# A change to a kernel

A Trainium2 kernel in raw Bass. Each change is traced through the code before it is run; then its result is given, and at the end why.

## The inputs

From the reference program:

~~~python
D_MODEL = 2048
BATCH = 1
SEQ = 256
DEPTH = 1
DEC_BATCH = 8
DEC_SEQ = 1
PAST_LEN = 2048
PAGE_SIZE = 128
N_QK_HEADS = 16
N_V_HEADS = 32
HEAD_K = 128
HEAD_V = 128
KEY_DIM = N_QK_HEADS * HEAD_K
VAL_DIM = N_V_HEADS * HEAD_V
QKV_DIM = 2 * KEY_DIM + VAL_DIM
QKV_CONV = 4
CHUNK = 64
SC_DIM = D_MODEL
SC_CONV = 3
D_FF = ((8 * D_MODEL // 3 + 255) // 256) * 256
PLE_DIM = 256
EPS = 1e-6
IN_SIZES = (KEY_DIM, KEY_DIM, VAL_DIM, VAL_DIM, N_V_HEADS, N_V_HEADS,
            SC_DIM, SC_DIM, SC_DIM, D_MODEL, D_MODEL)
IN_DIM = sum(IN_SIZES)
IN_SPLITS = tuple(int(s) for s in np.cumsum(IN_SIZES)[:-1])
kernel_name = "hybrid_gdn_shortconv_decode_step"
_drawn_inputs = setup_inputs
def setup_inputs(seed: int = 0) -> dict:
    key = jax.random.key(seed)
    ks = jax.random.split(key, 32)
    f32 = jnp.float32
    def nrm(k, shape, scale):
        return jax.random.normal(k, shape, f32) * scale
    def gain(k, shape):
        return 1.0 + 0.02 * jax.random.normal(k, shape, f32)
    return {
        "x_prompt": nrm(ks[0], (BATCH, SEQ, D_MODEL), 1.0),
        "x_sample": nrm(ks[1], (DEC_BATCH, DEC_SEQ, D_MODEL), 1.0),
        "state_gdn": nrm(ks[2], (DEPTH, DEC_BATCH, N_V_HEADS, HEAD_K, HEAD_V), 0.05),
        "state_qkv_conv": nrm(ks[3], (DEPTH, DEC_BATCH, QKV_CONV - 1, QKV_DIM), 1.0),
        "state_short_conv": nrm(ks[4], (DEPTH, DEC_BATCH, SC_CONV - 1, SC_DIM), 1.0),
        "p_prompt": nrm(ks[5], (DEPTH, BATCH, SEQ, PLE_DIM), 1.0),
        "p_sample": nrm(ks[6], (DEPTH, DEC_BATCH, DEC_SEQ, PLE_DIM), 1.0),
        "attn_norm": gain(ks[7], (DEPTH, D_MODEL)),
        "w_in": nrm(ks[8], (DEPTH, D_MODEL, IN_DIM), D_MODEL ** -0.5),
        "qkv_conv_w": nrm(ks[9], (DEPTH, QKV_CONV, QKV_DIM), QKV_CONV ** -0.5),
        "a_log": jnp.log(jax.random.uniform(ks[10], (DEPTH, N_V_HEADS), f32, 1.0, 16.0)),
        "dt_bias": nrm(ks[11], (DEPTH, N_V_HEADS), 0.1),
        "gdn_norm": gain(ks[12], (DEPTH, HEAD_V)),
        "w_gdn_out": nrm(ks[13], (DEPTH, VAL_DIM, D_MODEL), VAL_DIM ** -0.5),
        "sconv_w": nrm(ks[14], (DEPTH, SC_CONV, SC_DIM), SC_CONV ** -0.5),
        "w_sconv_out": nrm(ks[15], (DEPTH, SC_DIM, D_MODEL), SC_DIM ** -0.5),
        "w_o": nrm(ks[16], (DEPTH, D_MODEL, D_MODEL), D_MODEL ** -0.5),
        "ffn_norm": gain(ks[17], (DEPTH, D_MODEL)),
        "w_ffn_gate": nrm(ks[18], (DEPTH, D_MODEL, D_FF), D_MODEL ** -0.5),
        "w_ffn_up": nrm(ks[19], (DEPTH, D_MODEL, D_FF), D_MODEL ** -0.5),
        "w_ffn_down": nrm(ks[20], (DEPTH, D_FF, D_MODEL), D_FF ** -0.5),
        "ple_norm": gain(ks[21], (DEPTH, D_MODEL)),
        "w_ple_gate": nrm(ks[22], (DEPTH, D_MODEL, D_MODEL), D_MODEL ** -0.5),
        "w_ple_proj": nrm(ks[23], (DEPTH, PLE_DIM, D_MODEL), PLE_DIM ** -0.5),
        "final_norm": gain(ks[24], (D_MODEL,)),
    }
def setup_inputs(seed=0):
    import zlib
    import numpy as np
    out = dict(_drawn_inputs(seed))
    spreads = {}
    factors = {'gdn_norm': 8.0, 'ffn_norm': 4.616, 'ple_norm': 8.0, 'final_norm': 2.832}
    for name, (base, spread) in spreads.items():
        noise = np.random.default_rng([zlib.crc32(name.encode()), seed]).standard_normal(out[name].shape)
        drawn = base * np.exp(spread * noise) if base else spread * noise
        out[name] = __import__('jax').numpy.asarray(drawn.astype(out[name].dtype))
    for name, factor in factors.items():
        out[name] = (out[name] * factor).astype(out[name].dtype)
    return out
~~~

## The kernel

This version passes the check below. Parts that the changes do not touch are left out, as marked.

~~~python
from contextlib import ExitStack
import concourse.bass as bass
from concourse import mybir
F32 = mybir.dt.float32
F32R = mybir.dt.float32r
I8 = mybir.dt.int8
ALU = mybir.AluOpType
ACT = mybir.ActivationFunctionType
ds = bass.ds
P = 128
COLS = 256
KT = 4
RAW = 4
SPLIT = 4
AHEAD = 3
CH = 128
# ... lines 17 to 20 left out
class Count:
    def __init__(self, sem):
        self.sem, self.base, self.k, self.it, self.per = sem, 0, 0, None, 0
# ... lines 24 to 28 left out
    def inc(self, ins):
        ins.then_inc(self.sem, 1)
        self.k += 1
        return ins
    def settle(self, eng):
        v = self.base + self.k
        eng.wait_ge(self.sem, v if self.it is None else self.it * self.per + v)
class Pair:
    def __init__(self, rows, col, kts, rhs, tiles=2, kind="", arg=0, kt0=0, xready=None):
        self.rows, self.col, self.kts, self.rhs, self.tiles = rows, col, kts, rhs, tiles
# ... lines 39 to 44 left out
def trunk(nc, I, O):
    D = I["w_in"].shape[1]
    T = I["x_prompt"].shape[1]
    NB = I["x_sample"].shape[0]
    N = T + NB
    DTL = D // P
    HV = I["state_gdn"].shape[2]
# ... lines 52 to 66 left out
    BLK = T // P
    NCH = T // CH
# ... lines 69 to 71 left out
    def at(name, shape, dt, offset):
        return nc.alloc_sbuf_tensor_at(name, list(shape), dt, offset=offset)
    def size(shape, dt):
        n = 1 if dt is I8 else 4
        for s in shape[1:]:
            n *= s
        return (n + 31) // 32 * 32
# ... lines 79 to 89 left out
    ident = new("ident", [P, P])
    ones = new("ones", [P, P])
    later = new("later", [P, CH])
    vec = new("vec", [P, 369])
# ... lines 94 to 98 left out
    regO = top[0]
# ... lines 100 to 113 left out
    S = new("S", [P, 4, P])
# ... lines 115 to 120 left out
    Gc = new("Gc", [32, T])
# ... lines 122 to 129 left out
    tokk = new("tokk", [P, 3, NCH, 4])
# ... lines 131 to 133 left out
    stg2 = scb
    cs = at("cs", [P, NCH, 4 * CH], F32, sv_at)
# ... lines 136 to 145 stand in the diff
    regS = regT + 8 * DTL * N
    chunkS = at("chunkS", [P, 2, 16, P], F32, regS)
    kqs = at("kqs", [P, HK, NB, 2], F32, regS + 16384)
    so = at("so", [P, 5, NB, HV], F32, regS)
    dTs = at("dTs", [P, 2, P], F32, regS + 8192)
    sq2 = at("sq2", [P, 2, 2 * HK, NB], F32, regT)
# ... lines 152 to 170 left out
    hT_d = nc.dram_tensor("h_scratch", [P, DTL * N], F32).ap()
# ... lines 172 to 176 left out
    with ctx:
        bank = [ctx.enter_context(nc.psum_tensor(f"bank{i}", [P, 512], F32)) for i in range(8)]
        def sem(name):
            return ctx.enter_context(nc.semaphore(name))
        raw_loaded = [sem(f"raw_loaded{i}") for i in range(RAW)]
        hi_ready, lo_ready, piece_used = sem("hi_ready"), sem("lo_ready"), sem("piece_used")
        pair_free = [sem("pair_free0"), sem("pair_free1")]
# ... lines 184 to 193 stand in the diff
        z_scaled = sem("z_scaled")
        conv_done, silu_done = sem("conv_done"), sem("silu_done")
        sconv_done, yb_ready = sem("sconv_done"), sem("yb_ready")
        st_in, st_turned, st_ready = sem("st_in"), sem("st_turned"), sem("st_ready")
        tails_turned, tails_staged, tails_stored = sem("tails_turned"), sem("tails_staged"), sem("tails_stored")
        sct_turned, sct_staged, sct_stored = sem("sct_turned"), sem("sct_staged"), sem("sct_stored")
        rows_left = sem("rows_left")
        g = {n: sem("g_" + n) for n in (
# ... lines 202 to 207 left out
        gate_scaled = sem("gate_scaled")
        s_in = [sem("s_in0"), sem("s_in1")]
        s_used, kq_ready, kq_sq, kq_sum, kq_rec, kq_root = (sem(n) for n in ("s_used", "kq_ready", "kq_sq", "kq_sum", "kq_rec", "kq_root"))
        kq_prod, kq_dot, d_ready, d_turned, d_rows, d_stored = (sem(n) for n in ("kq_prod", "kq_dot", "d_ready", "d_turned", "d_rows", "d_stored"))
        so_sq, so_sum, so_rec, so_root, so_done = (sem(n) for n in ("so_sq", "so_sum", "so_rec", "so_root", "so_done"))
        n_in = [sem("n_in0"), sem("n_in1")]
        n_scaled, n_done = sem("n_scaled"), sem("n_done")
        n_stored = [sem("n_stored0"), sem("n_stored1")]
# ... lines 216 to 221 left out
        out_stored, states_shifted = sem("out_stored"), sem("states_shifted")
# ... lines 223 to 254 left out
            Phase("first", 1, [mk(win, lambda it: A0, X, "ab", tiles=1, xr="attn")] + layer_pairs(const(0))),
# ... lines 256 to 283 left out
        for ph in phases:
# ... lines 285 to 334 left out
        DVE_STEP = {"cur": {0: ("exponents",), 5: ("lt",), 13: ("qn",), 16: ("qkt",), 26: ("mask",), 27: ("e0",),
                            28: ("ktok",), 29: ("u0",), 31: ("r",)},
                    "prev": {1: ("e1",), 3: ("u1",), 4: ("s2",), 9: ("o",)},
                    "first": {8: ("exponents",), 9: ("lt",)}}
        NORM = {"first": 0, "ffn0r": 1, "pgate": 2}
        SUMMED = ("wo", "down1")
        def turned_at(ph, j, lag):
            i = (j - lag) // 4
            return i if ph.name == "pgate" and j >= lag and (j - lag) % 4 == 0 and i < NPB - 1 else None
# ... lines 344 to 352 stand in the diff
                    kt = q.kt0
                    for n in q.kts:
                        p = ph.p0 + j
                        if p >= RAW:
                            sp.wait_ge(lo_ready, mul(it, ph.pieces, p - RAW + 1))
                        sp.dma_start(raw[:, p % RAW, 0:n, :], q.rows[:, kt:kt + n, ds(q.col(it), COLS)]).then_inc(raw_loaded[p % RAW], 16)
# ... lines 359 to 367 left out
            for q in range(4):
                c = slice(512 * q, 512 * q + 512)
                for b in range(BLK):
                    sp.wait_ge(y_out[b], q + 1)
                    sp.dma_start(yo[0, b * P:(b + 1) * P, c], yrow[:, b, c]).then_inc(out_stored, 16)
            sp.wait_ge(y_out[BLK], 1)
            sp.dma_start(O["y_sample"][:, 0, :], yrow[0:NB, BLK, :]).then_inc(out_stored, 16)
# ... lines 375 to 384 left out
        def _(pool):
# ... lines 386 to 403 left out
            for q in range(4):
                rows = unit[SB * q:SB * q + SB, :, :]
                mine.settle(pool)
                mine.inc(pool.affine_select(out=rows, in_=rows, compare_op=ALU.not_equal, fill=1.0, base=-q,
                                            pattern=[[-4, QC], [1, SB]], channel_multiplier=0))
            mine.settle(pool)
# ... lines 410 to 424 stand in the diff
                pool.dma_start(O["gdn_p"][0, 0, ds(4 * grp, 4), :, :].rearrange("h k v -> k h v"), S[:, :, :]).then_inc(g["stored"], 16)
            def finish(grp):
                pool.wait_ge(sct_staged, grp + 1)
                pool.sem_inc(pool_passed, 1)
                pool.dma_start(O["sc_p"][0, 0, :, ds(grp * COLS, COLS)], stg2[0:2, :, :].rearrange("p a b -> p (a b)")[:, 0:COLS]).then_inc(sct_stored, 16)
                pool.dma_start(O["sc_s"][0, :, 1, ds(grp * COLS, COLS)], stg2[2:10, :, :].rearrange("p a b -> p (a b)")[:, 0:COLS]).then_inc(sct_stored, 16)
# ... lines 431 to 433 left out
            def solve(grp):
                pool.wait_ge(g["blk_in"], grp * 64 + 64)
                pool.sem_inc(pool_passed, 1)
# ... lines 437 to 446 left out
            def decay_rows(grp):
                pool.dma_start(blk[:, :, :].rearrange("p a b -> p (a b)"),
                               G_d[ds(4 * grp, 4), :].rearrange("h t -> (h t)").partition_broadcast(P)).then_inc(g["gb"], 16)
# ... lines 450 to 463 left out
            def solution_out(grp):
# ... lines 465 to 469 left out
                pool.sem_inc(pool_passed, 1)
# ... lines 471 to 473 left out
            def tails_out(grp):
                pool.wait_ge(tails_staged, grp + 1)
                pool.sem_inc(pool_passed, 1)
                for i in range(8):
                    col = 2 * KEY + grp * 512 + i * P if i < 4 else grp * COLS + (i - 4) * P if i < 6 else KEY + grp * COLS + (i - 6) * P
                    pool.dma_start(O["qkv_p"][0, 0, :, ds(col, P)], stg[11 * i:11 * i + 3, :]).then_inc(tails_stored, 16)
                    pool.dma_start(O["qkv_s"][0, :, 2, ds(col, P)], stg[11 * i + 3:11 * i + 11, :]).then_inc(tails_stored, 16)
            def group(grp, first, last):
# ... lines 482 to 486 left out
                if not last:
                    decay_rows(grp + 1)
                tails_out(grp)
            pool.wait_ge(g_ready, 1)
# ... lines 491 to 497 stand in the diff
            finish_state(NG - 1)
# ... lines 499 to 503 left out
            def first_pass(b, c):
                pool.dma_start(chunkS[:, c, :, :], I["state_gdn"][0, b, 16 * c:16 * c + 16, :, :].rearrange("h k v -> k h v")).then_inc(s_in[c], 16)
            first_pass(0, 0)
            first_pass(0, 1)
            with pool.Fori(1, NB) as b:
                for c in range(2):
                    pool.wait_ge(s_used, 2 * b + c - 1)
                    pool.sem_inc(pool_passed, 1)
# ... lines 512 to 516 left out
            pool.wait_ge(xlo_ready, XR["mix"] + DTL)
            pool.dma_start(h[:, :, :].rearrange("p k t -> p (k t)"), hT_d).then_inc(h_in, 16)
# ... lines 519 to 546 left out
            pool.dma_start(prow[:, 0, :], I["p_prompt"][0, 0, 0:P, :]).then_inc(p_in, 16)
            pool.dma_start(prow[:, 1, :], I["p_prompt"][0, 0, P:2 * P, :]).then_inc(p_in, 16)
            pool.dma_start(prow[0:NB, 2, :], I["p_sample"][0, :, 0, :]).then_inc(p_in, 16)
            pool.memset(ssum[:, :, :], 1.0).then_inc(ssum_set, 1)
            squares_in(1)
            pool.dma_start(gain[:, :], I["final_norm"].partition_broadcast(P)).then_inc(gain_in, 16)
            pool.wait_ge(rstd_ready, 4)
            pool.wait_ge(y_gained, NPB)
            pool.tensor_tensor(yrow[0:NB, BLK, :], yrow[0:NB, BLK, :], rs[0:NB, BLK:BLK + 1].to_broadcast([NB, D]), ALU.mult).then_inc(y_out[BLK], 1)
        @block.tensor
        def _(pe):
# ... lines 558 to 569 stand in the diff
                mm(bank[4][:, 0:N], ones[:, :], acc[:, 1, :], False, True).then_inc(sum_ready, 1)
            def turn_out(i):
# ... lines 572 to 580 left out
            def gdn(slot, gr):
# ... lines 582 to 684 left out
                elif slot == "osum":
# ... lines 686 to 688 left out
                    mm(B[7][:, :], ones[:, :], PT[:, 1, :]).then_inc(g["osum"], 1)
                elif slot == "sct":
                    pe.wait_ge(sconv_done, gr + 1)
                    pe.wait_ge(g["kcopied"], min(gr + 2, NG))
                    for t in range(2):
                        m = pe.transpose(B[6][0:10, t * P:(t + 1) * P], tail[:, 8 + t, 0:10], ident[:, :])
                    m.then_inc(sct_turned, 1)
# ... lines 696 to 707 stand in the diff
                            src = q[:, c * CH:(c + 1) * CH]
                            pe.transpose(bank[7][:, n * 32:(n + 1) * 32], src, ident[0:32, 0:32])
                            n += 1
                    mm(bank[5][:, :], ones[0:32, :], dgs[:, 0:16, :].rearrange("p a b -> p (a b)"))
                    mm(bank[6][:, 0:32], ones[0:32, :], dgs[:, 16, :]).then_inc(tok_turned, 1)
                elif ph.name == "sb" and j == 1:
                    pe.wait_ge(kq_sq, 1)
                    mm(bank[5][:, 0:256], ones[:, :], sq2[:, 0, :, :].rearrange("p a b -> p (a b)")).then_inc(kq_sum, 1)
                elif ph.name == "sb" and j == 4:
                    pe.wait_ge(kq_prod, 1)
                    mm(bank[6][:, 0:HK * NB], ones[:, :], sq2[:, 0, 0:HK, :].rearrange("p a b -> p (a b)")).then_inc(kq_dot, 1)
# ... lines 719 to 727 left out
                elif ph.name == "yb0" and j == 2:
                    pe.wait_ge(d_ready, 1)
# ... lines 730 to 737 stand in the diff
                    turn_out(turned_at(ph, j, 6))
# ... lines 739 to 748 stand in the diff
                for n, u in enumerate(range(5 * batch, min(5 * batch + 5, DTL))):
                    m = pe.transpose(b[:, 96 * n:96 * n + 96], st_rows[:, u, :], ident[0:96, 0:96])
                if batch == 3:
                    for u in range(4):
                        m = pe.transpose(b[:, 96 + 64 * u:160 + 64 * u], sc_rows[:, u, :], ident[0:64, 0:64])
                m.then_inc(st_turned, 1)
            def body(ph, it):
                j = 0
                for qi, q in enumerate(ph.pairs):
# ... lines 758 to 762 left out
                    for m_ in q.kts:
# ... lines 764 to 776 left out
                        m.then_inc(piece_used, 1)
# ... lines 778 to 780 left out
            def work(when, ph, it):
                if when == "body":
# ... lines 783 to 801 stand in the diff
                        for b in range(BLK):
                            pe.transpose(bank[5 + k][:, b * P:(b + 1) * P], prow[:, b, k * P:(k + 1) * P], ident[:, :])
                        m = pe.transpose(bank[5 + k][:, T:N], prow[0:NB, BLK, k * P:(k + 1) * P], ident[0:NB, 0:NB])
# ... lines 805 to 808 left out
        def _(act):
            mine = Count(act_self)
            vw = I["qkv_conv_w"][0].rearrange("j (t p) -> (j t) p", p=P)
            act.dma_start(vrow[:, 0, :], vw[0:P]).then_inc(v_in, 16)
            act.dma_start(vrow[:, 1, :], vw[P:2 * P]).then_inc(v_in, 16)
            act.dma_start(vrow[0:48, 2, :], I["sconv_w"][0].rearrange("j (t p) -> (j t) p", p=P)).then_inc(v_in, 16)
            for n, name in enumerate(("attn_norm", "ffn_norm", "ple_norm")):
                act.dma_start(vrow[48 + 16 * n:64 + 16 * n, 2, :], I[name][0].rearrange("(t p) -> t p", p=P)).then_inc(v_in, 16)
# ... lines 817 to 824 stand in the diff
                    act.wait_ge(piece_used, cnt - SPLIT)
                act.activation(whi[:, at_ % SPLIT, :, :], raw[:, at_ % RAW, :, :], ACT.Copy).then_inc(hi_ready, 1)
            def split_ahead(ph, it, j):
                at_ = ph.p0 + j + AHEAD
# ... lines 829 to 831 left out
            def acc_square(ph, i):
# ... lines 833 to 837 left out
                act.activation(dst, h[:, 2 * i:2 * i + 2, :], ACT.Square).then_inc(acc_sq, 1)
            def out_squares(i):
# ... lines 840 to 843 left out
                for b in range(BLK + 1):
                    r = P if b < BLK else NB
                    act.activation(junk[0:r, b, c], bank[5 + b][0:r, 0:COLS], ACT.Square, accum_out=ssum[0:r, b, i:i + 1]).then_inc(y_squared, 1)
# ... lines 847 to 854 left out
            def gdn(slot, gr):
# ... lines 856 to 871 left out
                elif slot == "kcopy":
                    act.wait_ge(g["kk"], gr + 1)
                    for n in range(4):
                        m = act.activation(Tt[:, 0, n * P:(n + 1) * P], bank[6][:, n * P:(n + 1) * P], ACT.Square,
                                           accum_out=ksum[:, n // 2, n % 2:n % 2 + 1])
# ... lines 877 to 888 left out
                elif slot == "vcopy":
# ... lines 890 to 892 left out
                    for c in range(NCH):
                        for j in range(2):
                            m = act.activation(vTok[:, c, 2 * j:2 * j + 2, :].rearrange("p b c -> p (b c)"), bank[6 + c][:, 2 * j * P:(2 * j + 2) * P], ACT.Copy,
                                               scale=klen[:, c, j:j + 1])
# ... lines 897 to 909 left out
                elif slot == "osq":
                    act.wait_ge(g["o1"], gr + 1)
                    act.activation(vTok[:, 1, :, :].rearrange("p b c -> p (b c)"), bank[7][:, :], ACT.Copy)
                    act.activation(PT[:, 1, :], bank[7][:, :], ACT.Square).then_inc(g["osq"], 1)
                elif slot == "oroot":
                    act.wait_ge(g["osum"], gr + 1)
                    act.activation(PT[:, 0, :], bank[4][:, :], ACT.Ln, scale=1.0 / P, bias=eps[:, :])
                    act.activation(PT[:, 1, :], bank[7][:, :], ACT.Ln, scale=1.0 / P, bias=eps[:, :]).then_inc(g["olog"], 1)
                    act.wait_ge(g["olog"], gr + 1)
                    act.activation(PT[:, :, :], PT[:, :, :], ACT.Exp, scale=-0.5).then_inc(g["oroot"], 1)
                elif slot == "sct":
# ... lines 921 to 926 stand in the diff
                bk = bank[2 * par], bank[2 * par + 1]
                free = lambda m: m.then_inc(pair_free[par], 1)
                if q.kind == "ab":
# ... lines 930 to 936 stand in the diff
                    mine.settle(act)
# ... lines 938 to 950 stand in the diff
                        act.wait_ge(h_stored, 16)
# ... lines 952 to 992 left out
                elif q.kind == "pp":
                    act.wait_ge(piece_used, piece(ph, it, qi))
# ... lines 995 to 1004 left out
                    m.then_inc(pg_done, 1)
# ... lines 1006 to 1013 stand in the diff
                                       bank[5 + b % 3][:, 0:96 * nu].rearrange("p (u q r) -> p q u r", u=nu, q=4), ACT.Copy)
# ... lines 1015 to 1020 left out
                elif ph.name in ("ffn0r", "pproj") and j == 0:
# ... lines 1022 to 1029 stand in the diff
                elif ph.name == "sb" and j == 0:
                    act.wait_ge(g["o"], NG + 1)
                    act.activation(sq2[:, 0, :, :], smp[:, 0:2 * HK, :], ACT.Square).then_inc(kq_sq, 1)
# ... lines 1033 to 1035 left out
                elif ph.name == "yb0" and j == 2:
                    act.wait_ge(d_turned, 1)
                    act.activation(dTs[:, :, :].rearrange("p a b -> p (a b)"), bank[5][:, 0:2 * P], ACT.Copy).then_inc(d_rows, 1)
                    act.activation(so[:, 3, :, :], so[:, 2, :, :], ACT.Square).then_inc(so_sq, 1)
# ... lines 1040 to 1042 left out
                elif ph.name in ("ffn0s", "ffn1s") and j % 8 in (2, 3, 4, 5):
# ... lines 1044 to 1046 left out
                    for i in range(4 * quarter, 4 * quarter + 4):
                        m = act.activation(sS[:, s, i, :], sS[:, s, i, :], ACT.Copy,
                                           scale=bc[:, ds(it * 2 + (s + 1), 1), 16 * c + i:16 * c + i + 1].rearrange("p a b -> p (a b)"))
# ... lines 1050 to 1053 left out
            def work(when, ph, it):
# ... lines 1055 to 1073 left out
                if name == "first":
                    act.wait_ge(vec_ready, 1)
# ... lines 1076 to 1083 stand in the diff
                elif name == "yb0":
                    freed_all(act, by["sb"])
# ... lines 1086 to 1091 left out
                elif name == "wo":
                    act.wait_ge(piece_used, ph.p0)
                    freed_all(act, by["ya1"])
                    plain_split(lambda kt: sgB[:, kt, :])
                elif name == "ffn0r":
                    act.wait_ge(piece_used, ph.p0)
                    freed_all(act, by["wo"])
                    scaled_hi(320)
                elif name == "ffn1r":
                    act.wait_ge(piece_used, ph.p0)
# ... lines 1102 to 1119 left out
        def _(dve):
# ... lines 1121 to 1125 left out
            def split(at_, cnt):
                dve.wait_ge(hi_ready, cnt)
                dve.tensor_tensor(wlo[:, at_ % SPLIT, :, :], raw[:, at_ % RAW, :, :], f32(whi[:, at_ % SPLIT, :, :]),
                                  ALU.subtract).then_inc(lo_ready, 1)
# ... lines 1130 to 1134 left out
            def norm_split(xr, gain, psum=False):
                def copy(kt):
                    dve.wait_ge(x_turned, kt + 1)
                    dve.tensor_copy(hpro[:, kt, :], bank[kt % 8][:, 0:N]).then_inc(h_copied, 1)
                if psum:
                    copy(0)
                for kt in range(DTL):
                    if psum and kt + 1 < DTL:
                        copy(kt + 1)
                    dve.wait_ge(xhi_ready, xr + kt + 1)
# ... lines 1145 to 1150 stand in the diff
                    dve.tensor_tensor(dst[1][:, kt, :], src(kt), f32(dst[0][:, kt, :]), ALU.subtract).then_inc(xlo_ready, 1)
            def norm_mean(n):
                dve.wait_ge(sum_ready, n + 1)
                mine.inc(dve.tensor_scalar(rstd[:, :], bank[4][:, 0:N], 1.0 / D, EPS, ALU.mult, ALU.add))
                mine.settle(dve)
                dve.reciprocal(rstd[:, :], rstd[:, :]).then_inc(mean_ready, 1)
                dve.wait_ge(rstd_ready, n + 1)
            def out_gains(i):
                if i == 0:
                    dve.wait_ge(gain_in, 16)
                for b in range(BLK + 1):
                    r = P if b < BLK else NB
                    dve.wait_ge(y_squared, (BLK + 1) * i + b + 1)
# ... lines 1164 to 1262 left out
            def conv(first, taps, wcol, done):
                for j in range(taps):
                    for t in range(2):
# ... lines 1266 to 1273 left out
                        if t == 1:
                            if j < taps - 1:
                                mine.inc(m)
# ... lines 1277 to 1282 stand in the diff
                bk = bank[2 * par], bank[2 * par + 1]
                free = lambda m: m.then_inc(pair_free[par], 1)
                dve.wait_ge(piece_used, piece(ph, it, j - 1)) if q.kind != "pp" else None
                B = [b[:, 0:N] for b in bk]
                if q.kind == "ab":
# ... lines 1288 to 1316 stand in the diff
                    m.then_inc(z_scaled, 1)
# ... lines 1318 to 1426 left out
                                              f32(ahi[:, ds((ax(it) + r) * 2 + t, 1), :]), ALU.subtract)
                    m.then_inc(a_ready, 1)
# ... lines 1429 to 1434 stand in the diff
                    dve.tensor_copy(tok[:, 0, :, :], tv(0))
                    dve.tensor_copy(tok[:, 1, :, :], tv(1))
# ... lines 1437 to 1462 left out
                elif ph.name == "yb0" and j == 1:
                    dve.wait_ge(s_used, 2 * NB)
                    R = bank[4][:, :].rearrange("p (b h r) -> p b h r", b=NB, h=HV)
# ... lines 1466 to 1497 left out
            def work(when, ph, it):
# ... lines 1499 to 1506 left out
                    return
# ... lines 1508 to 1520 stand in the diff
                           "ya1": lambda kt: o_all[:, DTL + kt, :], "wo": lambda kt: sgB[:, kt, :]}[name]
# ... lines 1522 to 1546 left out
def kernel(**inputs):
# ... lines 1548 to 1551 left out
    arrays, I = {}, {}
    for name in _INS:
        a = np.ascontiguousarray(inputs[name])
        arrays[f"in_{name}"] = a
        I[name] = nc.dram_tensor(f"in_{name}", a.shape, mybir.dt.from_np(a.dtype), kind="ExternalInput").ap()
    one, T, D = inputs["x_prompt"].shape
    depth, NB, HV, DK, DV = inputs["state_gdn"].shape
# ... lines 1559 to 1562 left out
    O = {n: nc.dram_tensor(f"out_{n}", s, F32, kind="ExternalOutput").ap() for n, s in shapes.items()}
# ... lines 1564 to 1566 left out
~~~

## The check

Each version is built for the chip and then run in the instruction-level simulator with its race detector on. The run must end, and the outputs must be finite and agree with the reference within bounds. A version can fail by a data race, a semaphore race, a deadlock, NaN or inf, wrong values, a read of memory that it has not written, or a refusal by the build. The simulator fills memory that was never written with NaN and refuses most reads of bytes that still belong to an earlier tile. The race detector takes semaphore waits and drains, with what follows from them, as order. Queue order serves between TensorE's matmuls and transposes, except in the row-tile case below; on another engine it does not order a compute instruction's write after an earlier compute instruction's read, whatever the distance. It also counts as data races, when nothing orders them, two engines on one PSUM bank and 32-partition quadrant, reads included; two matmuls from different row tiles of one tiling mode into one bank and quadrant; and two Pool instructions in which different Q7 cores both read or both write the same 16 partitions, the cores being counted from each operand's start partition. A wait on an engine's compute instruction covers its earlier compute instructions. Most reads of SBUF or PSUM bytes last written under another tensor's name are refused, padding included.

## Change 1, to the kernel above

~~~diff
--- before.py
+++ after.py
@@ -136,10 +136,13 @@
     hpro = at("hpro", [P, DTL, N], F32, regO)
     st_rows = at("st_rows", [96, DTL, P], F32, regO + size([P, HV, N], F32))
     sc_rows = at("sc_rows", [64, 4, P], F32, regO + size([P, HV, N], F32) + 8192)
-    sqr = at("sqr", [P, DTL, N], F32, regO + size([P, DTL, N], F32))
+    sqr = at("sqr", [P, D], F32, regO + size([P, DTL, N], F32))
     xrow = at("xrow", [P, BLK + 1, D], F32, regT)
     vrow = at("vrow", [P, 3, P], F32, regT + size([P, BLK + 1, D], F32))
     prep = at("prep", [64, 11, N], F32, regT + size([P, BLK + 1, D], F32) + 2048)
+    arow = at("arow", [DTL, P], F32, regO + size([P, HV, N], F32) + 8192 + 2048)
+    xsum = at("xsum", [P, BLK + 1], F32, regO + size([P, DTL, N], F32) + 8192)
+    xdiag = at("xdiag", [P, BLK + 1, P], F32, regO + size([P, DTL, N], F32) + 8192 + 64)
     dgs = at("dgs", [32, 1 + 2 * NB, HV], F32, regT)
     sgA = at("sgA", [P, DTL, N], F32, regT)
     sgB = at("sgB", [P, DTL, N], F32, regT + 4 * DTL * N)
@@ -184,10 +187,11 @@
         xhi_ready, xlo_ready = sem("xhi_ready"), sem("xlo_ready")
         sq_ready, sum_ready, mean_ready, rstd_ready = sem("sq_ready"), sem("sum_ready"), sem("mean_ready"), sem("rstd_ready")
         act_self, dve_self, pool_self = sem("act_self"), sem("dve_self"), sem("pool_self")
-        pool_passed, dve_passed = sem("pool_passed"), sem("dve_passed")
+        pool_passed = sem("pool_passed")
         ident_ready = sem("ident_ready")
-        consts_ready, x_in, v_in, vec_turned, vec_ready = (sem(n) for n in ("consts_ready", "x_in", "v_in", "vec_turned", "vec_ready"))
-        x_turned, h_copied, h_stored, col_in = (sem(n) for n in ("x_turned", "h_copied", "h_stored", "col_in"))
+        consts_ready, v_in, vec_turned, vec_ready = (sem(n) for n in ("consts_ready", "v_in", "vec_turned", "vec_ready"))
+        x_in = [sem(f"x_in{q}") for q in range(4)]
+        x_turned, h_copied, h_stored = (sem(n) for n in ("x_turned", "h_copied", "h_stored"))
         soft_in, soft_ready, g_ready, rows_ready = (
             sem(n) for n in ("soft_in", "soft_ready", "g_ready", "rows_ready"))
         ea_ready, diag_ready, tok_turned, tok_ready = (sem(n) for n in ("ea_ready", "diag_ready", "tok_turned", "tok_ready"))
@@ -344,9 +348,12 @@
         block = ctx.enter_context(nc.Block())
         @block.sync
         def _(sp):
-            for b in range(BLK):
-                sp.dma_start(xrow[:, b, :], I["x_prompt"][0, b * P:(b + 1) * P, :]).then_inc(x_in, 16)
-            sp.dma_start(xrow[0:NB, BLK, :], I["x_sample"][:, 0, :]).then_inc(x_in, 16)
+            sp.dma_start(arow[:, :], I["attn_norm"][0].rearrange("(t p) -> t p", p=P)).then_inc(x_in[0], 16)
+            for q in range(4):
+                c = slice(512 * q, 512 * q + 512)
+                for b in range(BLK):
+                    sp.dma_start(xrow[:, b, c], I["x_prompt"][0, b * P:(b + 1) * P, c]).then_inc(x_in[q], 16)
+                sp.dma_start(xrow[0:NB, BLK, c], I["x_sample"][:, 0, c]).then_inc(x_in[q], 16)
             def body(ph, it):
                 j = 0
                 for q in ph.pairs:
@@ -410,15 +417,12 @@
             pool.nop().then_inc(consts_ready, 1)
             stq = I["state_qkv_conv"][0].rearrange("b j n -> (b j) n")
             sts = I["state_short_conv"][0].rearrange("b j n -> (b j) n")
-            pool.wait_ge(x_in, 16 * (BLK + 1))
+            for q in range(4):
+                pool.wait_ge(x_in[q], 16 * (BLK + (1 if q else 2)))
             for q in range(4):
                 pool.dma_start(st_rows[24 * q:24 * q + 24, :, :].rearrange("r u p -> r (u p)"), stq[:, q * 2048:(q + 1) * 2048]).then_inc(st_in, 16)
             for q in range(4):
                 pool.dma_start(sc_rows[16 * q:16 * q + 16, :, :].rearrange("r u p -> r (u p)"), sts[:, q * 512:(q + 1) * 512]).then_inc(st_in, 16)
-            pool.wait_ge(h_copied, DTL)
-            pool.dma_start(hT_d, hpro[:, :, :].rearrange("p k t -> p (k t)")).then_inc(h_stored, 16)
-            pool.dma_start(O["qkv_s"][0, :, 0:2, :], I["state_qkv_conv"][0, :, 1:3, :]).then_inc(states_shifted, 16)
-            pool.dma_start(O["sc_s"][0, :, 0:1, :], I["state_short_conv"][0, :, 1:2, :]).then_inc(states_shifted, 16)
             def finish_state(grp):
                 pool.wait_ge(g["s2"], grp + 1)
                 pool.sem_inc(pool_passed, 1)
@@ -491,7 +495,12 @@
             pool.dma_start(G_d, Gc[:, :]).then_inc(g["rows"], 16)
             pool.wait_ge(g["rows"], 16)
             decay_rows(0)
+            pool.wait_ge(h_copied, DTL)
+            pool.wait_ge(piece_used, 8)
+            pool.dma_start(hT_d, hpro[:, :, :].rearrange("p k t -> p (k t)")).then_inc(h_stored, 16)
             group(0, True, False)
+            pool.dma_start(O["qkv_s"][0, :, 0:2, :], I["state_qkv_conv"][0, :, 1:3, :]).then_inc(states_shifted, 16)
+            pool.dma_start(O["sc_s"][0, :, 0:1, :], I["state_short_conv"][0, :, 1:2, :]).then_inc(states_shifted, 16)
             for grp in range(1, NG - 1):
                 group(grp, False, False)
             group(NG - 1, False, True)
@@ -558,12 +567,11 @@
             pe.sem_inc(sct_turned, 1)
             def mm(out, lhsT, rhs, start=True, stop=True):
                 return pe.matmul(out, lhsT, rhs, start=start, stop=stop)
-            def norm_sums(tiles):
-                for kt in tiles:
-                    pe.wait_ge(sq_ready, kt + 1)
-                    m = mm(bank[4][:, 0:N], ones[:, :], sqr[:, kt, :], kt == 0, kt == DTL - 1)
-                if tiles[-1] == DTL - 1:
-                    m.then_inc(sum_ready, 1)
+            def row_sums():
+                pe.wait_ge(diag_ready, 1)
+                for b in range(BLK):
+                    mm(bank[4][:, b * P:(b + 1) * P], ones[:, :], xdiag[:, b, :])
+                mm(bank[4][:, T:N], ones[0:NB, :], xdiag[0:NB, BLK, 0:NB]).then_inc(sum_ready, 1)
             def acc_sums(n):
                 pe.wait_ge(acc_done, (NPB - 1) * n)
                 mm(bank[4][:, 0:N], ones[:, :], acc[:, 0, :], True, False)
@@ -696,12 +704,14 @@
             def extra(ph, it, j):
                 for step, gr in steps(PE_STEP, ph, it, j):
                     gdn(step, gr)
-                if ph.name == "first" and j < 4:
-                    turn_states(j)
+                if ph.name == "first" and j == 1:
+                    turn_vec()
+                if ph.name == "first" and 3 <= j < 7:
+                    turn_states(j - 3)
                 if ph.name == "first" and j == 9:
                     pe.wait_ge(st_ready, 4)
                     pe.wait_ge(rows_ready, 1)
-                    pe.wait_ge(diag_ready, 1)
+                    pe.wait_ge(diag_ready, 2)
                     n = 0
                     for q in (Gc, prep[0:32, 3, :], prep[0:32, 5, :], prep[0:32, 6, :]):
                         for c in range(NCH):
@@ -730,8 +740,8 @@
                     for i in range(2):
                         m = pe.transpose(bank[5][:, i * P:(i + 1) * P], so[:, 0, :, :].rearrange("p a b -> p (a b)")[:, i * P:(i + 1) * P], ident[:, :])
                     m.then_inc(d_turned, 1)
-                elif ph.name == "first" and j < 4:
-                    norm_sums(range(4 * j, 4 * j + 4))
+                elif ph.name == "first" and j == 3:
+                    row_sums()
                 elif ph.name in ("ffn0r", "pgate") and j == 2:
                     acc_sums(NORM[ph.name])
                 elif turned_at(ph, j, 6) is not None:
@@ -739,10 +749,18 @@
                 elif ph.name == "yb0" and j == 4:
                     pe.wait_ge(so_sq, 1)
                     mm(bank[7][:, 0:256], ones[:, :], so[:, 3, :, :].rearrange("p a b -> p (a b)")).then_inc(so_sum, 1)
+            def turn_vec():
+                pe.wait_ge(v_in, 16 * 10)
+                pe.wait_ge(h_copied, DTL)
+                pe.wait_ge(xhi_ready, DTL)
+                for i in range(3):
+                    r = 113 if i == 2 else P
+                    m = pe.transpose(bank[5][:, i * P:i * P + r], vrow[0:r, i, :], ident[0:r, 0:r])
+                m.then_inc(vec_turned, 1)
             def turn_states(batch):
                 if batch == 0:
                     pe.wait_ge(st_in, 16 * 8)
-                    pe.wait_ge(h_copied, DTL)
+                    pe.wait_ge(vec_ready, 2)
                 elif batch == 3:
                     pe.wait_ge(st_ready, 1)
                 b = bank[5 + batch % 3]
@@ -783,19 +801,22 @@
                     return body(ph, it)
                 if ph.name == "first":
                     pe.wait_ge(ident_ready, 1)
-                    pe.wait_ge(v_in, 16 * 8)
-                    for i in range(3):
-                        r = 113 if i == 2 else P
-                        m = pe.transpose(bank[i][:, 0:r], vrow[0:r, i, :], ident[0:r, 0:r])
-                    m.then_inc(vec_turned, 1)
-                    pe.wait_ge(vec_ready, 1)
-                    pe.wait_ge(x_in, 16 * (BLK + 1))
+                    for _ in range(40):
+                        mm(bank[7][:, 0:P], ident[:, :], ident[:, :])
+                    pe.wait_ge(x_in[0], 16 * (BLK + 2))
+                    pe.transpose(bank[7][:, 0:DTL], arow[:, :], ident[0:DTL, 0:DTL]).then_inc(vec_turned, 1)
                     for kt in range(DTL):
+                        if kt % 4 == 0 and kt > 0:
+                            pe.wait_ge(x_in[kt // 4], 16 * (BLK + 1))
+                        if kt == 7:
+                            pe.wait_ge(vec_ready, 1)
                         if kt >= 8:
                             pe.wait_ge(h_copied, kt - 7)
+                            pe.wait_ge(xhi_ready, kt - 7)
                         for b in range(BLK):
                             pe.transpose(bank[kt % 8][:, b * P:(b + 1) * P], xrow[:, b, kt * P:(kt + 1) * P], ident[:, :])
                         pe.transpose(bank[kt % 8][:, T:N], xrow[0:NB, BLK, kt * P:(kt + 1) * P], ident[0:NB, 0:NB]).then_inc(x_turned, 1)
+                    pe.wait_ge(h_copied, 9)
                 elif ph.name == "pproj":
                     pe.wait_ge(p_in, 16 * (BLK + 1))
                     for k in range(PD // P):
@@ -817,8 +838,8 @@
             act.dma_start(vrow[96:112, 2, :], I["final_norm"].rearrange("(t p) -> t p", p=P)).then_inc(v_in, 16)
             act.dma_start(vrow[112:113, 2, :], I["gdn_norm"]).then_inc(v_in, 16)
             with nc.allow_non_contiguous_dma(reason="32 values each, once"):
-                act.dma_start(prep[0:HV, 10, 0:1], I["a_log"].rearrange("o h -> h o")).then_inc(col_in, 16)
-                act.dma_start(prep[0:HV, 10, 1:2], I["dt_bias"].rearrange("o h -> h o")).then_inc(col_in, 16)
+                act.dma_start(prep[0:HV, 10, 0:1], I["a_log"].rearrange("o h -> h o")).then_inc(v_in, 16)
+                act.dma_start(prep[0:HV, 10, 1:2], I["dt_bias"].rearrange("o h -> h o")).then_inc(v_in, 16)
             def split(n, at_, cnt):
                 act.wait_ge(raw_loaded[at_ % RAW], n)
                 if at_ >= SPLIT:
@@ -921,6 +942,15 @@
                     act.wait_ge(sct_turned, gr + 2)
                     act.wait_ge(rows_left, gr + 1)
                     act.activation(stg2[0:10, :, :].rearrange("p a b -> p (a b)")[:, 0:COLS], bank[6][0:10, 0:2 * P], ACT.Copy).then_inc(sct_staged, 1)
+            def decay_rows():
+                R = slice(0, 32)
+                act.wait_ge(g_ready, 1)
+                act.activation(prep[R, 8, 0:NB], prep[R, 4, T:N], ACT.Exp)
+                act.activation(prep[R, 5, 0:T], Gc[:, :], ACT.Exp)
+                for c in range(NCH):
+                    m = act.activation(prep[R, 6, c * CH:(c + 1) * CH], Gc[:, c * CH:(c + 1) * CH], ACT.Exp,
+                                       scale=-1.0, bias=Gc[:, (c + 1) * CH - 1:(c + 1) * CH])
+                m.then_inc(rows_ready, 1)
             def evac(q, ph, it, qi):
                 n = ph.q0 + qi
                 par = n % 2
@@ -930,7 +960,7 @@
                     freed(act, ph, it, qi)
                     R = slice(0, 32)
                     mine.inc(act.activation(prep[R, 3, :], prep[32:64, 0, :], ACT.Sigmoid))
-                    act.wait_ge(col_in, 32)
+                    act.wait_ge(v_in, 16 * 10)
                     act.activation(prep[R, 10, 3:4], prep[R, 10, 0:1], ACT.Exp).then_inc(ea_ready, 1)
                     act.wait_ge(soft_in, 1)
                     mine.inc(act.activation(prep[R, 2, :], prep[R, 1, :], ACT.Abs))
@@ -938,13 +968,6 @@
                     mine.inc(act.activation(prep[R, 2, :], prep[R, 2, :], ACT.Exp, scale=-1.0))
                     mine.settle(act)
                     act.activation(prep[R, 2, :], prep[R, 2, :], ACT.Ln, bias=1.0).then_inc(soft_ready, 1)
-                    act.wait_ge(g_ready, 1)
-                    act.activation(prep[R, 8, 0:NB], prep[R, 4, T:N], ACT.Exp)
-                    act.activation(prep[R, 5, 0:T], Gc[:, :], ACT.Exp)
-                    for c in range(NCH):
-                        m = act.activation(prep[R, 6, c * CH:(c + 1) * CH], Gc[:, c * CH:(c + 1) * CH], ACT.Exp,
-                                           scale=-1.0, bias=Gc[:, (c + 1) * CH - 1:(c + 1) * CH])
-                    m.then_inc(rows_ready, 1)
                 elif q.kind == "z":
                     p, gx = q.arg
                     if ph.name == "first":
@@ -1006,8 +1029,10 @@
             def extra(ph, it, j):
                 for step, gr in steps(ACT_STEP, ph, it, j):
                     gdn(step, gr)
-                if ph.name == "first" and 1 <= j < 5:
-                    b = j - 1
+                if ph.name == "first" and j == 6:
+                    decay_rows()
+                if ph.name == "first" and 4 <= j < 8:
+                    b = j - 4
                     nu = min(5, DTL - 5 * b)
                     act.wait_ge(st_turned, b + 1)
                     m = act.activation(cst[:, :, :].rearrange("p (q u) r -> p q u r", q=4)[:, :, 5 * b:5 * b + nu, :],
@@ -1022,8 +1047,11 @@
                     acc_square(by["wo" if ph.name == "ffn0r" else "down1"], NPB - 1)
                 elif ph.name in NORM and j < 4:
                     if ph.name == "first":
-                        for kt in range(4 * j, 4 * j + 4):
-                            act.activation(sqr[:, kt, :], hpro[:, kt, :], ACT.Square).then_inc(sq_ready, 1)
+                        if j < BLK + 1:
+                            r = P if j < BLK else NB
+                            if j:
+                                act.wait_ge(sq_ready, j)
+                            act.activation(sqr[0:r, :], xrow[0:r, j, :], ACT.Square, accum_out=xsum[0:r, j:j + 1]).then_inc(sq_ready, 1)
                     if j == 3:
                         act.wait_ge(mean_ready, NORM[ph.name] + 1)
                         act.activation(rstd[:, :], rstd[:, :], ACT.Sqrt).then_inc(rstd_ready, 1)
@@ -1076,8 +1104,9 @@
                     for kt in range(DTL):
                         act.wait_ge(h_copied, kt + 1)
                         act.activation(xhi[:, kt, :], hpro[:, kt, :], ACT.Copy, scale=vec[:, 304 + kt:305 + kt]).then_inc(xhi_ready, 1)
-                    for p in range(AHEAD):
-                        split(16, p, p + 1)
+                        if kt in (5, 8, 11):
+                            p = (kt - 5) // 3
+                            split(16, p, p + 1)
                 elif name == "gates":
                     act.wait_ge(kq_dot, 1)
                     act.wait_ge(kq_ready, 1)
@@ -1145,6 +1174,9 @@
                     dve.scalar_tensor_tensor(out=xlo[:, kt, :], in0=(hpro if psum else h)[:, kt, :],
                                              scalar=vec[:, gain + kt:gain + kt + 1], in1=f32(xhi[:, kt, :]),
                                              op0=ALU.mult, op1=ALU.subtract).then_inc(xlo_ready, 1)
+                    if psum and kt in (6, 9, 12):
+                        p = (kt - 6) // 3
+                        split(p, p + 1)
             def plain_split(xr, src, n=DTL, dst=(xhi, xlo)):
                 for kt in range(n):
                     dve.wait_ge(xhi_ready, xr + kt + 1)
@@ -1277,6 +1309,32 @@
                                 mine.settle(dve)
                             else:
                                 m.then_inc(done, 1)
+            def decay_scan():
+                R = slice(0, 32)
+                dve.wait_ge(soft_in, 1)
+                dve.wait_ge(soft_ready, 1)
+                mine.inc(dve.tensor_scalar(prep[R, 1, :], prep[R, 1, :], 0.0, None, ALU.max))
+                mine.inc(dve.memset(prep[R, 7, :], 1.0))
+                dve.wait_ge(ea_ready, 1)
+                mine.inc(dve.tensor_scalar(prep[R, 10, 2:3], prep[R, 10, 3:4], -1.0, None, ALU.mult))
+                mine.settle(dve)
+                mine.inc(dve.tensor_tensor(prep[R, 1, :], prep[R, 1, :], prep[R, 2, :], ALU.add))
+                mine.settle(dve)
+                mine.inc(dve.tensor_scalar(prep[R, 4, :], prep[R, 1, :], prep[R, 10, 2:3], None, ALU.mult))
+                mine.settle(dve)
+                for c in range(NCH):
+                    t = slice(c * CH, (c + 1) * CH)
+                    m = dve.tensor_tensor_scan(Gc[:, t], prep[R, 7, t], prep[R, 4, t], 0.0, ALU.mult, ALU.add)
+                m.then_inc(g_ready, 1)
+            def state_diagonals():
+                R = slice(0, 32)
+                dve.wait_ge(rows_ready, 1)
+                I32 = ident[R, 0:32]
+                dve.tensor_scalar(dgs[:, 0, :], I32, prep[R, 5, T - 1:T], None, ALU.mult)
+                for b in range(NB):
+                    dve.tensor_scalar(dgs[:, 1 + b, :], I32, prep[R, 8, b:b + 1], None, ALU.mult)
+                    m = dve.tensor_scalar(dgs[:, 1 + NB + b, :], I32, prep[R, 3, T + b:T + b + 1], None, ALU.mult)
+                m.then_inc(diag_ready, 1)
             def evac(q, ph, it, qi, j):
                 n = ph.q0 + qi
                 par = n % 2
@@ -1288,29 +1346,8 @@
                     R = slice(0, 32)
                     free(dve.tensor_tensor(prep[0:64, 0, :], bk[0][0:64, 0:N], rstd[0:64, :], ALU.mult))
                     dve.wait_ge(pair_free[0], 1)
-                    dve.wait_ge(col_in, 32)
+                    dve.wait_ge(v_in, 16 * 10)
                     dve.tensor_scalar(prep[R, 1, :], prep[R, 0, :], prep[R, 10, 1:2], None, ALU.add).then_inc(soft_in, 1)
-                    dve.wait_ge(soft_ready, 1)
-                    mine.inc(dve.tensor_scalar(prep[R, 1, :], prep[R, 1, :], 0.0, None, ALU.max))
-                    mine.inc(dve.memset(prep[R, 7, :], 1.0))
-                    dve.wait_ge(ea_ready, 1)
-                    mine.inc(dve.tensor_scalar(prep[R, 10, 2:3], prep[R, 10, 3:4], -1.0, None, ALU.mult))
-                    mine.settle(dve)
-                    mine.inc(dve.tensor_tensor(prep[R, 1, :], prep[R, 1, :], prep[R, 2, :], ALU.add))
-                    mine.settle(dve)
-                    mine.inc(dve.tensor_scalar(prep[R, 4, :], prep[R, 1, :], prep[R, 10, 2:3], None, ALU.mult))
-                    mine.settle(dve)
-                    for c in range(NCH):
-                        t = slice(c * CH, (c + 1) * CH)
-                        m = dve.tensor_tensor_scan(Gc[:, t], prep[R, 7, t], prep[R, 4, t], 0.0, ALU.mult, ALU.add)
-                    m.then_inc(g_ready, 1)
-                    dve.wait_ge(rows_ready, 1)
-                    I32 = ident[R, 0:32]
-                    dve.tensor_scalar(dgs[:, 0, :], I32, prep[R, 5, T - 1:T], None, ALU.mult)
-                    for b in range(NB):
-                        dve.tensor_scalar(dgs[:, 1 + b, :], I32, prep[R, 8, b:b + 1], None, ALU.mult)
-                        m = dve.tensor_scalar(dgs[:, 1 + NB + b, :], I32, prep[R, 3, T + b:T + b + 1], None, ALU.mult)
-                    m.then_inc(diag_ready, 1)
                 elif q.kind == "z":
                     for t in range(2):
                         m = dve.tensor_tensor(B[t], B[t], rstd[:, :], ALU.mult)
@@ -1429,6 +1466,20 @@
             def extra(ph, it, j):
                 for step, gr in steps(DVE_STEP, ph, it, j):
                     gdn(step, gr)
+                if ph.name == "first" and j == 1:
+                    dve.wait_ge(vec_turned, 2)
+                    dve.tensor_copy(vec[:, 0:304], bank[5][:, 0:304])
+                    dve.tensor_copy(vec[:, 320:369], bank[5][:, 320:369]).then_inc(vec_ready, 1)
+                elif ph.name == "first" and j == 2:
+                    for b in range(BLK + 1):
+                        r = P if b < BLK else NB
+                        dve.wait_ge(sq_ready, b + 1)
+                        m = dve.tensor_scalar(xdiag[0:r, b, 0:r], ident[0:r, 0:r], xsum[0:r, b:b + 1], None, ALU.mult)
+                    m.then_inc(diag_ready, 1)
+                elif ph.name == "first" and j == 5:
+                    decay_scan()
+                elif ph.name == "first" and j == 7:
+                    state_diagonals()
                 if ph.name == "first" and j == 9:
                     dve.wait_ge(tok_turned, 1)
                     tv = lambda n: bank[7][:, n * 64:(n + 1) * 64].rearrange("p (c h) -> p c h", c=2)
@@ -1508,13 +1559,9 @@
                 name = ph.name
                 if name == "first":
                     dve.wait_ge(vec_turned, 1)
-                    dve.tensor_copy(vec[:, 0:P], bank[0][:, 0:P])
-                    dve.tensor_copy(vec[:, P:2 * P], bank[1][:, 0:P])
-                    dve.tensor_copy(vec[:, 2 * P:369], bank[2][:, 0:113]).then_inc(vec_ready, 1)
+                    dve.tensor_copy(vec[:, 304:320], bank[7][:, 0:DTL]).then_inc(vec_ready, 1)
                     dve.wait_ge(vec_ready, 1)
                     norm_split(0, 304, True)
-                    for p in range(AHEAD):
-                        split(p, p + 1)
                     dve.wait_ge(consts_ready, 1)
                 elif name in ("yb0", "ya0", "ya1", "wo"):
                     src = {"yb0": lambda kt: yb[:, kt, :], "ya0": lambda kt: o_all[:, kt, :],
~~~

### Trace

1. Hunks, in diff order.
- Layout: `sqr` becomes [P, D]; new `arow`, `xsum`, `xdiag`, placed from regO.
- Semaphores: `dve_passed` and `col_in` go; `x_in` becomes four.
- SP: `arow` load, then x in four column quarters.
- Pool start: waits on four `x_in`; the hpro store and the state shifts leave.
- Pool later: the hpro store after `decay_rows(0)`, the shifts after `group(0, ...)`.
- PE: `norm_sums` becomes `row_sums` (bank 4, j 3); `turn_vec` at j 1 (bank 5); `turn_states` at j 3..6; `diag_ready` 2 at j 9; a new start with 40 warming matmuls in bank 7.
- ACT: the two column loads count on `v_in`; `decay_rows` at j 6; state copies at j 4..7; squares of `xrow` at j 0..2; splits inside the xhi loop.
- DVE: splits inside `norm_split`; `decay_scan` j 5; `state_diagonals` j 7; vec copies j 1; `xdiag` j 2; a short vec copy at the start.

2. Layout. D=2048, N=264, DTL=16, so hpro takes 16896 bytes from regO. sqr is 16896..25088, xsum starts at 25088 with 12 bytes, xdiag is 25152..26688. All lie below 33792, where st_rows starts. sc_rows ends at 33792+8192+2048=44032, and arow takes 44032..44544. What else lies there is in left-out lines, so nothing is concluded from it.

3. Counts. `x_in[0]`: arow 16, two blocks 32, sample 16, total 64; PE waits 16*(BLK+2)=64 and Pool the same. The others total 48 and are waited at 48. `v_in`: 3+3+2+2=10 loads, waits 160. Every wait asks for the full sum, so no partial count can satisfy one.

4. PE start. The warming matmuls write bank 7 columns 0..127, then the K=16 transpose of arow writes bank 7 columns 0..15. Both start at row 0 and are not two row tiles of one tiling mode; TensorE matmuls complete in program order per the Trainium skill's TensorE page. DVE reads bank 7 after `vec_turned` 1. Can the kt=7 transpose hit bank 7 during that read? `if kt == 7: pe.wait_ge(vec_ready, 1)` prevents it. For kt=8, `h_copied` 1 frees bank 0; for kt=15, `h_copied` 8 frees bank 7.

5. Start cycles. ACT splits after kt 5, 8, 11; DVE takes them after kt 6, 9, 12. At DVE kt=6, copies 0..7 are done and `hi_ready` 1 needs only ACT through kt 5. ACT kt=8 needs `h_copied` 9, which DVE makes in its kt=7 trip. PE kt=8 needs `xhi_ready` 1 and kt=15 needs 8. All point backwards, so the start proceeds.

6. Can PE matmul too early, since `lo_ready` used to follow the whole norm_split? `lo_ready` 1 now follows xlo of kt 0..6 while piece 0 uses kt 0..3; 2 follows kt 9, piece 1 uses up to 7; 3 follows kt 12, piece 2 uses up to 11; piece 3 comes from DVE's j 0. Each xlo waited for its xhi, so the operands are present. Bank 0 was last filled by kt=8: `pe.wait_ge(h_copied, 9)` covers that copy. Pair 1's banks 2 and 3 come after `turn_vec`'s `h_copied` 16.

7. vec. At j 1 bank 5 is written after `h_copied` 16, hence after kt=13's copy. The width is 256+113=369. DVE copies 0:304 and 320:369; 304:320 is row 48 on of the third block, attn_norm, already held from arow. Does any DVE reader of vec lack a wait for `vec_ready` 2? PE waits for 2 in `turn_states(0)`, then issues `row_sums`, and DVE waits `sum_ready` in `norm_mean`. That orders DVE; `mean_ready` passes it to ACT. The same `vec_ready` 2 guards bank 5 against the state transposes.

8. Norm. ACT squares xrow at j 0, 1, 2 into sqr, waiting on its own `sq_ready` between the overwrites; xsum columns are separate. xrow's loads reach ACT through x_turned and `h_copied` 16. DVE waits `sq_ready` b+1 and writes xdiag[:,0:2,:] and [0:8,2,0:8], exactly what PE reads. `ones[0:NB]` with 8 columns fills bank 4 columns 256..263, so norm_mean's 264 columns are all written. Each matmul starts its own group on disjoint columns and none adds later, so the bank-wide bit clear of the PSUM page does no harm. The value is each token's sum of squares in every partition, as before. `ones` is ordered through DVE's `consts_ready` and `diag_ready`.

9. j 2..4 cycles. PE j 3 needs `st_in` 128 (Pool, behind x_in only), `vec_ready` 2 (DVE j 1) and `diag_ready` 1 (DVE j 2, ACT j 2). DVE j 3 needs PE j 3; ACT j 3 needs DVE's `mean_ready`; DVE then needs ACT's sqrt. No wait points forward. Split of piece 6 at ACT j 3 needs `piece_used` 3, likewise behind.

10. Decay. The ab evac leaves `soft_in`, `ea_ready` and `soft_ready`. DVE j 5 overwrites prep row 1 after `soft_ready`, which covers ACT's Abs read; `g_ready` follows. ACT j 6 waits `g_ready` and gives `rows_ready`; DVE j 7 waits that. PE j 9 waits `diag_ready` 2, the second increment. The settles moved with their increments.

dgs occupies 2176 bytes at regT, over xrow. Does its write race with the new ACT squares of xrow? ACT issued these before `rows_ready`, a wait on which covers them; PE's reads are behind x_turned.

11. States. ACT copies batch j-4 after `st_turned`; PE batch 0 is at j 3 and batch 3 at j 6 with `st_ready` 1 from ACT j 4. ACT finishes at j 7. The first conv pair ends at j 7 at the earliest; its wait for the states is in left-out lines.

12. Late hpro store. ACT's z evac in "first" waits `h_stored` 16 before going on. Pool reaches the store after `g_ready` (DVE j 5), the G_d trip and `piece_used` 8. Piece 7 needs ACT's split at j 4 and no z evac, the earliest of which follows j 7. So the store is not behind that wait. `h_stored`, a DMA completion, still guards the reuse of hpro. The shifted state rows 0:2 and 0:1 do not meet tails_out's row 2 or finish's row 1.

13. Weighing. No fault follows from the printed lines. The riskiest new accesses are matmul piece 0 on bank 0 beside DVE's copies, which `pe.wait_ge(h_copied, 9)` covers, and dgs over xrow, which `rows_ready` covers. What stays open is arow's neighbours and left-out uses of removed names. The forecast is a pass.

Verdict before the run: it passes the check (chance of passing: 80 in 100).

### Result

The version passed the check. It also gave the right result on a Trainium2 chip.

## Why change 1 passed

A near version failed with a data race:

~~~text
PsumBankConflict: PSUM bank conflict (core 0): PE WRITE(bank0) and the earlier DVE READ(bank0) both use PSUM bank 0, partitions 0-31, and nothing orders them: the earlier instruction is DVE instruction #18 and engine PE is only synchronized with DVE instructions through #17.
Prior Instruction I-24354 : DVE TensorCopy wait:S[x_turned]>=9 out=[dt.float32@hpro_95_set+2112:[[4224, 128], [1, 264]]] in=[dt.float32@bank0_set:[[512, 128], [1, 264]]]  update:S[h_copied]++1
[cut]
~~~

From that version to this one:

~~~diff
--- before.py
+++ after.py
@@ -751,5 +751,5 @@
                     mm(bank[7][:, 0:256], ones[:, :], so[:, 3, :, :].rearrange("p a b -> p (a b)")).then_inc(so_sum, 1)
             def turn_vec():
-                pe.wait_ge(v_in, 16 * 9)
+                pe.wait_ge(v_in, 16 * 10)
                 pe.wait_ge(h_copied, DTL)
                 pe.wait_ge(xhi_ready, DTL)
@@ -817,4 +817,5 @@
                             pe.transpose(bank[kt % 8][:, b * P:(b + 1) * P], xrow[:, b, kt * P:(kt + 1) * P], ident[:, :])
                         pe.transpose(bank[kt % 8][:, T:N], xrow[0:NB, BLK, kt * P:(kt + 1) * P], ident[0:NB, 0:NB]).then_inc(x_turned, 1)
+                    pe.wait_ge(h_copied, 9)
                 elif ph.name == "pproj":
                     pe.wait_ge(p_in, 16 * (BLK + 1))
@@ -833,5 +834,5 @@
             act.dma_start(vrow[:, 1, :], vw[P:2 * P]).then_inc(v_in, 16)
             act.dma_start(vrow[0:48, 2, :], I["sconv_w"][0].rearrange("j (t p) -> (j t) p", p=P)).then_inc(v_in, 16)
-            for n, name in ((1, "ffn_norm"), (2, "ple_norm")):
+            for n, name in enumerate(("attn_norm", "ffn_norm", "ple_norm")):
                 act.dma_start(vrow[48 + 16 * n:64 + 16 * n, 2, :], I[name][0].rearrange("(t p) -> t p", p=P)).then_inc(v_in, 16)
             act.dma_start(vrow[96:112, 2, :], I["final_norm"].rearrange("(t p) -> t p", p=P)).then_inc(v_in, 16)
@@ -960,5 +961,5 @@
                     R = slice(0, 32)
                     mine.inc(act.activation(prep[R, 3, :], prep[32:64, 0, :], ACT.Sigmoid))
-                    act.wait_ge(v_in, 16 * 9)
+                    act.wait_ge(v_in, 16 * 10)
                     act.activation(prep[R, 10, 3:4], prep[R, 10, 0:1], ACT.Exp).then_inc(ea_ready, 1)
                     act.wait_ge(soft_in, 1)
@@ -1346,5 +1347,5 @@
                     free(dve.tensor_tensor(prep[0:64, 0, :], bk[0][0:64, 0:N], rstd[0:64, :], ALU.mult))
                     dve.wait_ge(pair_free[0], 1)
-                    dve.wait_ge(v_in, 16 * 9)
+                    dve.wait_ge(v_in, 16 * 10)
                     dve.tensor_scalar(prep[R, 1, :], prep[R, 0, :], prep[R, 10, 1:2], None, ALU.add).then_inc(soft_in, 1)
                 elif q.kind == "z":
~~~

The weak place is bank 0 at the end of the start code. Transpose kt=8 fills it a second time, DVE copies it to `hpro`, and the "ab" pair then accumulates there. Change 1 moved DVE's splits into `norm_split`: the first, after kt=6, raises `lo_ready` to 1 when only copies 0 to 7 are issued. `copy(8)` comes in trip kt=7. Before the change all splits followed `norm_split`, so a wait on `lo_ready` covered every copy.

In this version `pe.wait_ge(h_copied, 9)` after the transposes restores that order.

The near version lacks this line. Its message names the DVE copy with `S[x_turned]>=9` and `hpro` offset 2112 = 8·264, which is kt=8, as DVE #18, with PE ordered only through #17. From the printed lines, one vec copy, eight bank copies, seven `xlo` writes and the first split make 17, so #17 is likely that split. The PE write is cut; it is likely the first matmul of piece 0.

The rule stands in the message and in the Trainium skill's PSUM page: two engines on one bank and 32-partition quadrant need an order, reads included. The page reports a hardware error and damaged data for such collisions; the near version on a chip: not run.

The trace in hindsight. Step 6 decided it: it saw that "`lo_ready` 1 now follows xlo of kt 0..6", that kt=8 filled bank 0 last, and that `pe.wait_ge(h_copied, 9)` covers that copy. The near version's message confirms exactly this pair of uses on the DVE side.

Steps 11 and 12 rest partly on left-out lines: the conv pair's wait for the states, and where the first z evacuation falls. Piece 3's split in step 6 and the full list of `vec` readers in step 7 also stand in left-out lines. The pass in the simulator and the right result on the chip settle, for this run, the doubts left in step 13 about `arow`'s neighbours and removed names.

To carry over. When a producer's increment is moved earlier inside a loop, list which later instructions its old position also covered; here the early `lo_ready` no longer covered the last DVE read of a reused PSUM bank, so that read needed its own wait.
